# A change to a kernel

A Trainium2 kernel in raw Bass. Each change is traced through the code before it is run; then its result is given, and at the end why.

## The inputs

From the reference program:

~~~python
D_MODEL = 1024
BATCH = 1
SEQ = 256
DEPTH = 1
MOBA_HEADS = 8
HEAD_DIM = 64
MOBA_WIDTH = MOBA_HEADS * HEAD_DIM
MOBA_BLOCK = 256
MOBA_TOPK = 3
MOBA_Q_CHUNK = 32
ROPE_THETA = 500000.0
ROPE_DIM = HEAD_DIM // 4
RWKV_HEADS = 8
RWKV_WIDTH = RWKV_HEADS * HEAD_DIM
RWKV_DECAY_LORA = 64
RWKV_AAA_LORA = 64
RWKV_GATE_LORA = 128
RWKV_SHIFT_WIDTH = 3 * RWKV_WIDTH + RWKV_DECAY_LORA + RWKV_AAA_LORA + RWKV_GATE_LORA
GN_EPS = 64e-5
IN_SIZES = (MOBA_WIDTH, MOBA_WIDTH, MOBA_WIDTH, RWKV_SHIFT_WIDTH, 2 * D_MODEL)
IN_WIDTH = sum(IN_SIZES)
PEER_HEADS = 8
PEER_NKEYS = 128
PEER_EXPERTS = PEER_NKEYS * PEER_NKEYS
PEER_QDIM = 256
PEER_HALF = PEER_QDIM // 2
PEER_TOPK = 16
PEER_CHUNK = 128
RMS_EPS = 1e-6
NEG_INF = -1e30
NSA_HEADS = 8
NSA_KV_HEADS = 2
NSA_GROUP = NSA_HEADS // NSA_KV_HEADS
NSA_HEAD_DIM = 128
CMP_BLOCK = 32
CMP_STRIDE = 16
CMP_HIDDEN = 256
SEL_BLOCK = 64
SEL_TOPK = 16
WINDOW = 512
NSA_Q_BLOCK = 64
MLA_HEADS = 8
MLA_Q_RANK = 384
MLA_KV_RANK = 256
def setup_inputs(seed=0):
    out = dict(first_inputs(seed))
    for name, value in second_inputs(seed + 1).items():
        if name != "x":
            out[name + "_2"] = value
    return out
def setup_inputs(seed=0):
    import zlib
    import numpy as np
    out = dict(_drawn_inputs(seed))
    spreads = {}
    factors = {'b_ada': 3.548,
     'norm1_g': 5.045,
     'q_norm_g': 8.0,
     'k_norm_g': 8.0,
     'rwkv_w2': 6.459,
     'rwkv_k_k': 32.446,
     'rwkv_k_a': 4.026,
     'rwkv_ln_g': 22.42,
     'rwkv_ln_b': 58.282,
     'norm2_g': 3.846,
     'b_ada_2': 3.708,
     'attn_norm_2': 8.0,
     'ffn_norm_2': 14.9,
     'nsa_q_norm_2': 8.0,
     'nsa_kc_norm_2': 91.175,
     'nsa_ks_norm_2': 8.0,
     'nsa_kw_norm_2': 8.0,
     'cmp_k_pe_2': 5.174,
     'mla_cq_norm_2': 8.0,
     'mla_ckv_norm_2': 8.0,
     'mla_q_norm_2': 8.0,
     'mla_k_norm_2': 8.0,
     'b_conv_2': 33.562,
     'cmp_v_pe_2': 6.534}
    for name, (base, spread) in spreads.items():
        noise = np.random.default_rng([zlib.crc32(name.encode()), seed]).standard_normal(out[name].shape)
        drawn = base * np.exp(spread * noise) if base else spread * noise
        out[name] = __import__('jax').numpy.asarray(drawn.astype(out[name].dtype))
    for name, factor in factors.items():
        out[name] = (out[name] * factor).astype(out[name].dtype)
    return out
~~~

## The kernel

This version passes the check below. Parts that the changes do not touch are left out, as marked.

~~~python
from contextlib import ExitStack
import numpy as np
import concourse.bass as bass
from concourse import mybir
F32 = mybir.dt.float32
F32R = mybir.dt.float32r
I32 = mybir.dt.int32
U32 = mybir.dt.uint32
ALU = mybir.AluOpType
ACT = mybir.ActivationFunctionType
AX = mybir.AxisListType.X
P = 128
S = 256
D = 1024
KT = D // P
# ... lines 16 to 24 left out
NK = 128
# ... lines 26 to 28 left out
CB, CS = 32, 16
NCMP = S // CS - CB // CS + 1
MLH = 8
FT = 2816 // P
PHASES = [("w_in", 42), ("proj", 8), ("w_out", 8), ("wq", 16), ("peer", 2 * NK),
          ("w_in2", 43), ("uq", 6), ("uk", 4), ("uv", 4), ("cmp_k", 8), ("cmp_v", 8), ("cmp_w2", 1),
          ("w_o", 8), ("ffn", 3 * FT)]
FIRST = {}
_n = 0
for _name, _count in PHASES:
    FIRST[_name] = _n
    _n += _count
TILES = _n
COUNT = dict(PHASES)
WIDTH = {"cmp_w2": 512, "uq": 768, "uk": 512, "uv": 512}
RINGED = ["w_in", "proj", "w_out", "wq", "w_in2", "uq", "uk", "uv", "w_o"]
RING0 = {}
_n = 0
for _name in RINGED:
    RING0[_name] = _n
    _n += COUNT[_name]
SLOTS = 6
# ... lines 51 to 57 stand in the diff
AHALF = D // 2
COLS = [("norm1_g", 8), ("norm2_g", 8), ("attn_norm_2", 8), ("ffn_norm_2", 8),
        ("b_ada", 48), ("b_ada_2", 48), ("rwkv_mu", 14), ("rwkv_w0", 4), ("rwkv_a0", 4), ("rwkv_k_k", 4),
        ("rwkv_k_a", 4), ("rwkv_r_k", 4), ("rwkv_ln_g", 4), ("rwkv_ln_b", 4), ("q_norm_g", 1), ("k_norm_g", 1),
        ("nsa_q_norm_2", 1), ("nsa_ks_norm_2", 1), ("nsa_kw_norm_2", 1), ("nsa_kc_norm_2", 1),
# ... lines 63 to 88 left out
def shape_constants():
# ... lines 90 to 113 left out
    def table(width):
        half = width // 2
# ... lines 116 to 134 left out
def build_layer_pair(nc, a):
    with ExitStack() as ctx:
# ... lines 137 to 145 left out
        part = sb("part", [P, 4])
        mod2 = sb("mod2", [P, ADA * KT])
        with ExitStack() as plain:
            def plain_sb(name, shape):
                return plain.enter_context(nc.sbuf_tensor(name, shape, F32))
            wring = plain_sb("wring", [P, SLOTS, D])
# ... lines 152 to 164 left out
        def col(name, i=0, n=1):
            return cols[:, COL[name] + i:COL[name] + i + n]
# ... lines 167 to 176 left out
        zs = r0["zs"].rearrange("p (m t) -> p m t", m=14)
# ... lines 178 to 180 left out
        rA, _ = region(arena, 11776, [("qk", 2048), ("vtok", 1024), ("select1", NS1)])
# ... lines 182 to 184 left out
        qk = rA["qk"].rearrange("p (m t) -> p m t", m=8)
        vtok = rA["vtok"].rearrange("p (b f) -> p b f", b=TT)
        crow = rA["crow"]
        aring = rA["aring"].rearrange("p (s n) -> p s n", s=ASLOTS)
        zraw = arena[:, 7680:7680 + 14 * 257].rearrange("p (m t) -> p m t", m=14)
# ... lines 190 to 271 left out
        landed = [sem(f"landed{i}") for i in range(SLOTS)]
        tile_done = sem("tile_done")
        ring_free = sem("ring_free")
        alanded = [sem(f"alanded{i}") for i in range(ASLOTS)]
        ada_used = sem("ada_used")
# ... lines 277 to 281 left out
        half_landed, half_free, half_kept = sem("half_landed"), sem("half_free"), sem("half_kept")
        slot_of = lambda n: n % SLOTS
        count_at = lambda n: 16 * (n // SLOTS + 1)
        class Steps:
            def __init__(self, eng, s):
                self.eng, self.s, self.n = eng, s, 0
            def did(self, ins):
                ins.then_inc(self.s, 1)
                self.n += 1
                return self.n
            def settle(self):
                self.eng.wait_ge(self.s, self.n)
            def then(self, ins):
                self.did(ins)
                self.settle()
        def blocks(slot, k, width=128, at=0):
            return wring[:, slot, at + k * width:at + (k + 1) * width]
        def ring_tiles(pe, name, body):
            first, count, ring0 = FIRST[name], COUNT[name], RING0[name]
            def one(slot, bk, landing, ring_n):
                pe.wait_ge(landed[slot], landing)
                if ring_n is not None:
                    pe.wait_ge(ring_free, ring_n)
                body(slot, bank[bk]).then_inc(tile_done, 1)
# ... lines 306 to 321 left out
        def ring_tiles_split(pe, name, k0=None, k1=None):
# ... lines 323 to 325 left out
            def one(k, i=0):
                n = first + k
                pe.wait_ge(lo_ready, SLOTS * i + nth_split[n])
                pe.wait_ge(ring_free, SLOTS * i + (ring0 + k - BANKS + 1))
                split8(pe, bank[(ring0 + k) % BANKS][:, 0:S], n).then_inc(tile_done, 1)
# ... lines 331 to 341 left out
        def lo_phase(eng, name, k0=None, k1=None):
            k0 = SKIP.get(name, 0) if k0 is None else k0
            k1 = COUNT[name] if k1 is None else k1
            first, rounds = FIRST[name], (k1 - k0) // SLOTS
            with eng.Fori(0, rounds) as i:
                for n in range(first + k0, first + k0 + SLOTS):
                    tile_lo(eng, n, SLOTS * i + nth_split[n])
            for n in range(first + k0 + rounds * SLOTS, first + k1):
                tile_lo(eng, n, nth_split[n])
# ... lines 351 to 358 left out
        nth_split = {n: i + 1 for i, n in enumerate(split_tiles)}
        def act_hi(act, n, landing, used):
            act.wait_ge(landed[n % SLOTS], landing)
            if used is not None:
                act.wait_ge(tile_done, used)
            act.copy(whi[:, n % HSLOTS, :], wring[:, n % SLOTS, :]).then_inc(hi_ready, 1)
        def tile_lo(eng, n, upper):
            eng.wait_ge(hi_ready, upper)
            eng.tensor_tensor(wlo[:, n % SLOTS, :], wring[:, n % SLOTS, :], whi[:, n % HSLOTS, :].bitcast(F32),
                              ALU.subtract).then_inc(lo_ready, 1)
# ... lines 369 to 393 left out
        def tile_wait(eng, name, k):
            eng.wait_ge(tile_done, FIRST[name] + k + 1)
# ... lines 396 to 402 left out
        def norm_act(act, n, rt):
            act.wait_ge(ss_ready, n + 1)
            act.activation(rt, bank[3][:, 0:S], ACT.Sqrt, scale=1.0 / D, bias=col("eps")).then_inc(rt_ready, 1)
# ... lines 406 to 411 left out
        def norm_shift(dve, n, shift):
            for k in range(KT):
                dve.tensor_scalar(xn[:, k, :], xn[:, k, :], gsc[:, n, k:k + 1], modc(shift, k),
                                  ALU.mult, ALU.add).then_inc(xn_ready, 1)
# ... lines 416 to 419 left out
        def x_rest(eng, n):
            for k in range(0, KT, 2):
                eng.wait_ge(x_hi, KT * n + k + 2)
                eng.tensor_tensor(xlo[:, k:k + 2, :], xn[:, k:k + 2, :], xboth[:, k:k + 2, 0, :].bitcast(F32),
                                  ALU.subtract).then_inc(x_lo, 1)
# ... lines 425 to 438 left out
        def att_pe(pe, jobs):
# ... lines 440 to 448 left out
            def turn(j):
# ... lines 450 to 476 left out
        def att_act(act, jobs):
            def exps(j):
                n, buf = j["n"], j["buf"]
# ... lines 480 to 488 left out
            def copy(j):
                n, buf = j["n"], j["buf"]
# ... lines 491 to 500 left out
        def att_dve(dve, v, jobs):
            def maxima(j):
                n, buf, mask = j["n"], j["buf"], j["masks"][j["kind"]]
# ... lines 504 to 506 left out
                o, mx = (n % 2) * 384, buf["mx"][:, 4 * (n % 3):4 * (n % 3) + 4]
                for b, (at, w) in enumerate(spans(j)):
                    ins = dve.tensor_tensor_reduce(buf["sm"][:, o + at:o + at + w], bank[n % 2][:, at:at + w],
                                                   mask[:, at:at + w], j["scale"], -3e38,
                                                   ALU.add, ALU.max, mx[:, b:b + 1])
                v.then(ins)
                dve.tensor_scalar(mx[:, 2:4], mx[:, 0:2], -1.0, None, ALU.mult).then_inc(a_max, 1)
            def reciprocals(j):
# ... lines 515 to 518 left out
                s = j["buf"]["sm2"][:, 8 * (n % 3):8 * (n % 3) + 8]
                if j["gate"] is None:
                    dve.reciprocal(s[:, 4:6], s[:, 0:2]).then_inc(a_rec, 1)
                else:
                    v.then(dve.reciprocal(s[:, 2:4], s[:, 0:2]))
# ... lines 524 to 529 left out
        def att_pool(pool, jobs):
            for j in jobs:
                n, buf = j["n"], j["buf"]
                pool.wait_ge(a_rec, n + 1)
                o = (n % 3) * 384
# ... lines 535 to 541 stand in the diff
        qr = rM["qn"].rearrange("p (m t) -> p m t", m=8)
        moba_jobs = [dict(n=h, group=h, first=True, last=True, kind="causal", scale=MD ** -0.5, gate=None,
                          q=[qr[:, h // 2, :]], k=[kz[:, h, :]], M=128, buf=att1,
                          v=lambda b, h=h: vtok[:, b, (h // 2) * 128:(h // 2) * 128 + 128],
                          rows=(lo, hi)[h % 2], out=om[(lo, hi)[h % 2], h // 2, :], masks=dict(causal=c1["causal"]))
# ... lines 547 to 551 left out
        def sp_ada(sp):
            sp.dma_start(crow, a["crow"][0:1, :].to_broadcast([P, D])).then_inc(crow_loaded, 16)
            for t in range(2 * KT):
                if t == ASLOTS:
                    sp_loads(sp)
                if t >= ASLOTS:
# ... lines 558 to 583 stand in the diff
                sp.wait_ge(tile_done, freed)
                sp.dma_start(wring[:, slot, 0:w], a["w"][n][:, 0:w]).then_inc(landed[slot], 16)
            rounds = count // SLOTS if count >= 2 * SLOTS else 0
            if rounds:
                with sp.Fori(0, rounds) as i:
# ... lines 589 to 592 left out
        def sp_peer(sp):
            def tile(n, i=0):
                sp.wait_ge(tile_done, SLOTS * i + (n - SLOTS + 1))
                sp.dma_start(wring[:, n % SLOTS, :], a["w"][SLOTS * i + n]).then_inc(landed[n % SLOTS], 16)
            def half(u, i):
                sp.wait_ge(half_free, 3 * i + (u + 1))
                sp.dma_start(rG["half"], a["ada2"][3 * i + u]).then_inc(half_landed, 16)
            def back(j):
                if j < 3:
                    sp.wait_ge(h_stored[j % 3], 16 * ((EARLY - 1 - j % 3) // 3 + 1))
# ... lines 603 to 605 left out
            for n in range(P0, P0 + SLOTS):
                tile(n)
            for j in range(EARLY):
                sp.wait_ge(h_early, j + 1)
                sp.dma_start(spill[j], ge[:, j % 3, :]).then_inc(h_stored[j % 3], 16)
                tile(P0 + j + SLOTS)
            for j in range(3):
                back(j)
            for j in range(EARLY - 1):
# ... lines 615 to 631 stand in the diff
        def dve_ada(dve, n):
            dve.wait_ge(alanded[n % ASLOTS], 16 * (n // ASLOTS + 1))
            src = aring[:, n % ASLOTS, :]
            dve.tensor_tensor_reduce(src, src, crow, 1.0, 0.0, ALU.mult, ALU.add, mod[:, n:n + 1]).then_inc(ada_used, 1)
        def dve_add_bias(dve, v, lo_m, hi_m):
            v.then(dve.tensor_tensor(mod[:, lo_m:hi_m], mod[:, lo_m:hi_m],
                                     cols[:, COL["b_ada"] + lo_m:COL["b_ada"] + hi_m], ALU.add))
        def dve_gsc(dve, v, n):
            gain = ("norm1_g", "norm2_g", "attn_norm_2", "ffn_norm_2")[n]
            v.then(dve.scalar_tensor_tensor(gsc[:, n, :], modc(3 * n + 1, 0, KT), 1.0, col(gain, 0, KT),
                                            ALU.add, ALU.mult))
        def pe_w_in(pe):
            pe.wait_ge(xn_ready, KT)
            for t in range(4):
                pe.wait_ge(landed[t], 16)
                if t >= BANKS:
                    pe.wait_ge(ring_free, t - BANKS + 1)
                matmul8_tokens(pe, bank[t % BANKS], t).then_inc(tile_done, 1)
            pe.wait_ge(x_lo, 4)
            ring_tiles_split(pe, "w_in", 4, MB_SUMS_AT)
            pe_moba_sums(pe)
            ring_tiles_split(pe, "w_in", MB_SUMS_AT, MB_GIVE_AT)
            pe_moba_give(pe)
# ... lines 655 to 661 stand in the diff
                    act_hi_of(act, "w_in", t + 2)
                tile_wait(act, "w_in", t)
                bk = bank[t % BANKS]
                if t < 4:
                    ins = act.copy(vtok[:, :, t * 128:(t + 1) * 128], bk[:, 0:S].rearrange("p (b f) -> p b f", b=TT))
                elif t < 18:
                    ins = act.copy(zraw[:, t - 4, 1:257], bk[:, 0:S])
                elif t < 26:
                    ins = act.copy(qk[:, t - 18, :], bk[:, 0:S])
                else:
                    ins = act.activation(gates[:, t - 26, :], bk[:, 0:S], ACT.Sigmoid)
# ... lines 673 to 695 stand in the diff
            v.then(dve.tensor_scalar(ang, ang, col("rope_inv"), None, ALU.mult))
            v.then(dve.tensor_scalar(kf, ang, 1.0 / (2 * np.pi), 12582912.0, ALU.mult, ALU.add))
            v.then(dve.tensor_scalar(kf, kf, 12582912.0, None, ALU.subtract))
            rest = 2 * np.pi
            for bits in (6.28125, None, 0):
                if bits is None:
                    bits = float(np.float32(np.round(rest * 2 ** 20) / 2 ** 20))
                elif bits == 0:
                    bits = float(np.float32(rest))
                v.then(dve.scalar_tensor_tensor(ang, kf, -bits, ang, ALU.mult, ALU.add))
                rest -= bits
            v.then(dve.tensor_scalar(ang, ang, float(np.float32(3.1415925)), -float(np.float32(3.1415925)),
                                     ALU.min, ALU.max))
            v.then(dve.tensor_scalar(cs, ang, -1.0, None, ALU.mult))
            v.then(dve.tensor_tensor(cs, cs, ang, ALU.min))
            dve.tensor_scalar(cs, cs, float(np.pi / 2), None, ALU.add).then_inc(trig_arg, 1)
        def act_trig(act):
            act.wait_ge(trig_arg, 1)
            act.activation(rM["sin"], rM["ang"], ACT.Sin)
# ... lines 715 to 731 stand in the diff
            dve.wait_ge(mb_rot, 1)
            for g in range(4):
                ins = dve.tensor_tensor(msq.rearrange("p (m t) -> p m t", m=8)[:, 2 * g:2 * g + 2, :],
                                        bank[3 + g][:, :].rearrange("p (m t) -> p m t", m=2), over(rM["sin"], 2),
                                        ALU.mult)
            v.then(ins)
            dve.wait_ge(zk_clear, 1)
            dve.tensor_tensor(mqn[:, 0:1024], mt1[:, 0:1024], msq[:, 0:1024], ALU.add).then_inc(mb_q, 1)
            for h, r in enumerate((lo, hi)):
                dve.tensor_tensor(kz[r, h::2, :], mt1[r, 1024:2048].rearrange("p (m t) -> p m t", m=4),
# ... lines 742 to 748 stand in the diff
                    mm = pe.matmul(bank[3][32 * g:32 * g + 32, 0:S], c1["sum_pair"][:, 32 * r:32 * r + 32],
                                   msq[:, (2 * g + r) * S:(2 * g + r + 1) * S], start=(r == 0), stop=(r == 1))
            mm.then_inc(mb_ss, 1)
        def pe_moba_give(pe):
            pe.wait_ge(mb_inv, 1)
            for g in range(4):
                for r in range(2):
                    mm = pe.matmul(bank[3 + g][:, r * S:(r + 1) * S],
                                   c1["give_pair"][32 * g:32 * g + 32, 128 * r:128 * r + 128],
                                   mrt[32 * g:32 * g + 32, 0:S], start=True, stop=True)
# ... lines 759 to 764 left out
        def pe_moba(pe):
            pe.wait_ge(ring_free, COUNT["w_in"])
            pe.wait_ge(mb_q, 3)
            att_pe(pe, moba_jobs)
        def act_moba_roots(act):
            act.wait_ge(mb_ss, 1)
            act.activation(mrt[:, 0:S], bank[3][:, 0:S], ACT.Sqrt, scale=1.0 / MD, bias=col("eps")).then_inc(mb_rt, 1)
# ... lines 772 to 798 left out
        def act_rwkv(act):
# ... lines 800 to 802 left out
            act.activation(lora_in_t[:, 1, :], zs[:, 13, :], ACT.Sigmoid).then_inc(lora_in, 1)
# ... lines 804 to 832 left out
        def dve_rwkv(dve, v):
# ... lines 834 to 843 left out
            dve.tensor_tensor(cml, cum, lw, ALU.subtract).then_inc(rw_cum, 1)
# ... lines 845 to 860 left out
                dve.tensor_tensor(ARt[r, :, 1, c], sixteen(Pc)[r], sixteen(r0["zs"][:, 0:1024])[r], ALU.mult)
                dve.tensor_tensor(BD[r, 0, :, c], sixteen(kk)[r], sixteen(t1)[r], ALU.mult)
                dve.tensor_tensor(BD[r, 1, :, c], sixteen(r0["zs"][:, 1024:2048])[r], sixteen(rR["Pinv"])[r], ALU.mult)
                ins = dve.tensor_copy(BD[r, 2, :, c], sixteen(r0["zs"][:, 2048:3072])[r])
# ... lines 865 to 876 left out
            for q in range(4):
# ... lines 878 to 883 left out
                dve.tensor_tensor(TTm[:, s, :], TTm[:, s, :], over(ident, 4), ALU.add).then_inc(t_init, 1)
# ... lines 885 to 889 left out
            def update(n):
# ... lines 891 to 896 left out
                dve.tensor_tensor(TTm[:, s, :], TTm[:, s, :], quad(bank[6 + n % 2]), ALU.add).then_inc(t_new, 1)
# ... lines 898 to 1084 left out
        def dve_proj(dve, v):
            g2v = gates.rearrange("p (k m) t -> p k m t", k=2)
            for m in range(KT):
# ... lines 1088 to 1090 left out
                dve.tensor_tensor(mix1[:, m, :], mixt[:, m % 2, 0, :], mixt[:, m % 2, 1, :], ALU.add).then_inc(ring_free, 1)
        def pe_w_out(pe):
            pe.wait_ge(ring_free, RING0["w_out"])
            ring_tiles(pe, "w_out", lambda slot, bk: matmul8(pe, bk[:, 0:S], slot, mix1))
        def dve_residual(dve, name, vec):
            for m in range(KT):
# ... lines 1097 to 1099 left out
                ins.then_inc(ring_free, 1)
            dve.wait_ge(ring_free, RING0[name] + COUNT[name])
        sc_ready, sc_copied, pick_ready, t3_turned, t3_ready = (sem("sc_ready"), sem("sc_copied"), sem("pick_ready"),
                                                                sem("t3_turned"), sem("t3_ready"))
        gate_arg, gate_exp, iota_ready = sem("gate_arg"), sem("gate_exp"), sem("iota_ready")
# ... lines 1105 to 1111 left out
        def pe_route(pe):
            pe.wait_ge(x_lo, 8)
            ring_tiles_split(pe, "wq")
            pe.wait_ge(ring_free, RING0["wq"] + COUNT["wq"])
# ... lines 1116 to 1124 left out
        def act_route(act):
# ... lines 1126 to 1128 left out
            for t in range(COUNT["wq"]):
                act_hi_of(act, "wq", t + 2)
                tile_wait(act, "wq", t)
                act.copy(qp[:, t, :], ring_bank("wq", t)[:, 0:S]).then_inc(ring_free, 1)
            for n in range(NR // 4):
# ... lines 1134 to 1147 stand in the diff
        def pe_early(pe, j, k0=0, k1=KT):
            n = P0 + j
            if k0 == 0:
                pe.wait_ge(landed[n % SLOTS], count_at(n))
                if j >= 3:
# ... lines 1153 to 1155 left out
            if k1 == KT:
                mm.then_inc(tile_done, 1)
        def act_early(act, j):
            act.wait_ge(tile_done, P0 + j + 1)
            if j >= 3:
                act.wait_ge(h_stored[j % 3], 16 * (j // 3))
            act.activation(ge[:, j % 3, :], bank[j % 3][:, 0:S], ACT.Gelu).then_inc(h_early, 1)
# ... lines 1163 to 1167 left out
        def top16(dve, v, rows):
            for values, _, row, _ in rows:
                v.did(dve.max(values[:, 0:8], row))
            v.settle()
            for values, index, row, scratch in rows:
                v.did(dve.max_index(index[:, 0:8], values[:, 0:8], row))
                v.did(dve.match_replace(scratch, values[:, 0:8], row, -3e38))
            v.settle()
            for values, _, _, scratch in rows:
                v.did(dve.max(values[:, 8:16], scratch))
            v.settle()
            for values, index, _, scratch in rows:
                v.did(dve.max_index(index[:, 8:16], values[:, 8:16], scratch))
        def dve_route(dve, v):
# ... lines 1182 to 1196 left out
            dve.tensor_tensor(gate[:, :, :], best[:, :, :], best[:, :, 0:1].to_broadcast([P, NQ, PK]), ALU.subtract)\
               .then_inc(gate_arg, 1)
# ... lines 1199 to 1229 left out
        GROUPS = S // 4
        def dve_hot(dve):
            for n in range(GROUPS):
# ... lines 1233 to 1240 left out
        def early_beside(n):
            j, k = divmod(n, KT)
            return (TURN_AFTER + j, k) if TURN_AFTER + j < EARLY else None
        def pe_gates(pe):
            for n in range(GROUPS):
# ... lines 1246 to 1252 left out
                if early_beside(n):
                    j, k = early_beside(n)
                    pe_early(pe, j, k, k + 1)
        def act_gates(act):
            for n in range(GROUPS):
                act.wait_ge(g_ready, n + 1)
                act.copy(G[:, 4 * n:4 * n + 4, :], bank[3 + n % 4][:, :].rearrange("p (t j) -> p t j", t=4))\
# ... lines 1260 to 1270 stand in the diff
                mm = three(pe, accs[m], n, m, Whi[:, wb, :], Wlo[:, wb, :], first and m % 2 == 0, last,
                           skip_group_check=True)
            return mm
        tok_accs = [[bank[4 + 2 * b + f] for f in range(2)] for b in range(TT)]
# ... lines 1275 to 1285 left out
        def pe_peer(pe):
            def up(j, n, split, free):
# ... lines 1288 to 1290 left out
                wide8(pe, bank[j % 3][:, :], n).then_inc(tile_done, 1)
            def down(j, n, split, weighed, first=False, last=False):
                pe.wait_ge(lo_ready, split)
                pe.wait_ge(w_ready, weighed)
                down_tokens(pe, n, j % 3, first, last).then_inc(tile_done, 1)
            def turn(j, i=0, free=True):
                n, m = u_tile(j), v_tile(j - 1)
                up(j, n, 6 * i + nth_split[n], 3 * i + (j - EARLY - 2) if free else None)
                down(j - 1, m, 6 * i + nth_split[m], 3 * i + j)
            pe.wait_ge(g_copied, GROUPS)
            pe.wait_ge(h_early, EARLY)
            for j in range(EARLY - 1):
# ... lines 1303 to 1318 left out
        def act_peer(act):
# ... lines 1320 to 1322 left out
            def weigh(j, i=0):
                act.wait_ge(w_gated, 3 * i + (j + 1))
                if j >= 3:
                    act.wait_ge(tile_done, (6 * i if j >= EARLY else 0) + (v_tile(j - 3) + 1))
                act.copy(Whi[:, j % 3, :], ge[:, j % 3, :]).then_inc(w_hi, 1)
            def turn(j, i=0, free=True):
                n = u_tile(j)
                hi(n + 2, i)
                act.wait_ge(tile_done, 6 * i + (n + 1))
                act.wait_ge(w_ready, 3 * i + (j - 2))
                act.copy(ge[:, j % 3, :], bank[j % 3][:, S:2 * S]).then_inc(h_rest, 1)
                act.wait_ge(h_summed, 3 * i + (j - EARLY + 1))
# ... lines 1335 to 1341 left out
            act.activation(rG["crow2"], rG["crow2"], ACT.Silu).then_inc(half_free, 1)
            for j in range(EARLY):
                if j > 0:
                    hi(P0 + EARLY + j + 1)
                weigh(j)
            for j in range(EARLY, EARLY + 3):
                turn(j)
            with act.Fori(0, PEER_ROUNDS - 1) as i:
                for j in range(EARLY + 3, EARLY + 6):
                    turn(j, i)
            turn(NK - 1)
            act.wait_ge(tile_done, P0 + COUNT["peer"])
# ... lines 1354 to 1356 left out
        def dve_peer(dve, v):
            def lo(n, i=0):
                if n < P0 + COUNT["peer"]:
                    tile_lo(dve, n, 6 * i + nth_split[n])
            def lower(j, i=0):
                b = j % 3
                dve.wait_ge(w_hi, 3 * i + (j + 1))
                dve.tensor_tensor(Wlo[:, b, :], ge[:, b, :], Whi[:, b, :].bitcast(F32), ALU.subtract).then_inc(w_ready, 1)
            def turn(j, i=0):
                n, b = u_tile(j), j % 3
                lo(n + 2, i)
                dve.wait_ge(h_rest, 3 * i + (j - EARLY + 1))
                dve.tensor_tensor(ge[:, b, :], bank[j % 3][:, 0:S], ge[:, b, :], ALU.add).then_inc(h_summed, 1)
                dve.wait_ge(gelu_ready, 3 * i + (j - EARLY + 1))
                g = G[:, :, 3 * i + j] if j < NK - 1 else G[:, :, j]
                dve.tensor_tensor(ge[:, b, :], ge[:, b, :], g, ALU.mult).then_inc(w_gated, 1)
                lo(n + 3, i)
                lower(j, i)
            def half(u, i, second):
# ... lines 1376 to 1384 stand in the diff
                dve.tensor_tensor(ge[:, j % 3, :], ge[:, j % 3, :], G[:, :, j], ALU.mult).then_inc(w_gated, 1)
                if j == EARLY - 1:
# ... lines 1387 to 1398 stand in the diff
            dve_add_bias(dve, v, 6 * KT, 12 * KT)
            for n in (2, 3):
                dve_gsc(dve, v, n)
            dve.wait_ge(tile_done, FIRST["peer"] + COUNT["peer"])
# ... lines 1403 to 1405 left out
            for m in range(KT):
                if m % 2 == 0:
                    dve.wait_ge(tok_turned, m // 2 + 1)
                ins = dve.scalar_tensor_tensor(hT[:, m, :], bank[m // 2][:, (m % 2) * S:(m % 2 + 1) * S], modc(5, m),
                                               hT[:, m, :], ALU.mult, ALU.add)
# ... lines 1411 to 1413 left out
        def dve_add_accs(dve, vec):
            for m in range(KT):
                ins = dve.scalar_tensor_tensor(hT[:, m, :], accs[m], modc(vec, m), hT[:, m, :], ALU.mult, ALU.add)
# ... lines 1417 to 1421 left out
        def pe_w_in2(pe):
            pe.wait_ge(xn_ready, 3 * KT)
            first, ring0 = FIRST["w_in2"], RING0["w_in2"]
            for k in range(5):
                n, r = first + k, ring0 + k
                pe.wait_ge(landed[n % SLOTS], count_at(n))
                pe.wait_ge(ring_free, r - BANKS + 1)
                matmul8_tokens(pe, bank[r % BANKS], n % SLOTS).then_inc(tile_done, 1)
# ... lines 1430 to 1439 left out
        def act_w_in2(act):
            for k in range(43):
# ... lines 1442 to 1455 left out
                ins.then_inc(ring_free, 1)
# ... lines 1457 to 1470 left out
        def dve_nsa(dve, v):
            f = r2["F2"]
            dve.wait_ge(ring_free, RING0["w_in2"] + 27)
# ... lines 1474 to 1476 left out
            dve.reciprocal(r2["rs"][:, 0:S], r2["rs"][:, 0:S]).then_inc(n_inv, 1)
# ... lines 1478 to 1498 left out
            for i, pe_name in enumerate(("cmp_k_pe", "cmp_v_pe")):
                for g in range(NG):
                    src = F2[:, 12 + 2 * i + g, :]
                    for half in range(CB // CS):
                        part = src[:, half * CS:half * CS + NCMP * CS].rearrange("p (n l) -> p l n", l=CS)
# ... lines 1504 to 1506 left out
        def dve_compressed(dve, v):
            kt = r2["cmt"][0:NCMP, 0:256].rearrange("p (g f) -> p g f", g=NG)
            st8 = r2["kst"][0:NCMP, :]
            dve.wait_ge(tile_done, FIRST["cmp_w2"] + 1)
# ... lines 1511 to 1521 left out
            dve.tensor_scalar(r2["kcT"][:, 0:30], bank[7][:, 0:30], col("nsa_kc_norm_2"), None, ALU.mult).then_inc(cm_kc, 1)
            dve.wait_ge(ring_free, RING0["w_in2"] + 43)
# ... lines 1524 to 1558 left out
        def pe_compress(pe, i, name, t0, t1):
            if i == 0 and t0 == 0:
                pe.wait_ge(cm_x, 1)
                pe.wait_ge(ring_free, RING0["uv"] + COUNT["uv"])
            for t in range(t0, t1):
                n = FIRST[name] + t
                pe.wait_ge(landed[slot_of(n)], count_at(n))
# ... lines 1566 to 1569 left out
                mm.then_inc(tile_done, 1)
        def pe_compressed(pe):
            n = FIRST["cmp_w2"]
            pe.wait_ge(landed[slot_of(n)], count_at(n))
# ... lines 1574 to 1589 left out
            mm.then_inc(tile_done, 1)
# ... lines 1591 to 1595 left out
        def act_nsa_roots(act):
            act.wait_ge(n_ss, 1)
            act.activation(r2["rs"][:, 0:S], bank[3][:, 0:S], ACT.Sqrt, scale=1.0 / 128, bias=col("eps")).then_inc(n_rt, 1)
            act.wait_ge(c_ss, 1)
            for k, n in enumerate((3, 2)):
                act.activation(crs[:, k, :], bank[4 + k][:, 0:S], ACT.Sqrt, scale=1.0 / (n * 128),
                               bias=col("eps")).then_inc(c_rt, 1)
        def act_compressed(act):
            for i, name in enumerate(("cmp_k", "cmp_v")):
                act.wait_ge(tile_done, FIRST[name] + 8)
# ... lines 1606 to 1613 left out
            act.activation(r2["kst"][0:NCMP, 2:4], r2["kst"][0:NCMP, 0:2], ACT.Sqrt, scale=1.0 / 128,
                           bias=col("eps")[0:NCMP]).then_inc(cm_rt, 1)
# ... lines 1616 to 1627 left out
        def dve_mla(dve, v):
            v.then(dve.memset(kro[:, :, :], 0.0))
            dve.wait_ge(ring_free, RING0["uq"] + 6)
            dve.tensor_tensor(sq14[:, 0:12, :], qb[:, :, :], qb[:, :, :], ALU.mult).then_inc(l_sq, 1)
            dve.wait_ge(l_rt, 1)
            dve.reciprocal(r2["rs"][:, 0:S], r2["rs"][:, 0:S]).then_inc(l_inv, 1)
# ... lines 1634 to 1642 left out
            dve.tensor_scalar(krr, F2[:, 21, :], col("mla_k_rope"), None, ALU.mult).then_inc(l_q, 1)
# ... lines 1644 to 1654 left out
            dve.wait_ge(ring_free, RING0["uk"] + 4)
# ... lines 1656 to 1659 left out
            dve.reciprocal(r2["rs"][:, 0:S], r2["rs"][:, 0:S]).then_inc(l_inv, 1)
# ... lines 1661 to 1667 left out
            dve.wait_ge(ring_free, RING0["uv"] + 4)
# ... lines 1669 to 1672 left out
            dve.tensor_tensor(oA[:, :, :], oA[:, :, :], oB[:, :, :], ALU.add).then_inc(mix_ready, 1)
# ... lines 1674 to 1733 left out
        def act_mla(act):
            for t in range(6):
                tile_wait(act, "uq", t)
                act.copy(qb[:, 2 * t:2 * t + 2, :], ring_bank("uq", t)[:, :].rearrange("p (m t) -> p m t", m=2))\
                   .then_inc(ring_free, 1)
            for t in range(4):
                tile_wait(act, "uk", t)
                act.copy(kb[:, 2 * t:2 * t + 2, :], ring_bank("uk", t)[:, :].rearrange("p (m t) -> p m t", m=2))\
                   .then_inc(ring_free, 1)
            for t in range(4):
                tile_wait(act, "uv", t)
                act.copy(vb[:, :, 2 * t:2 * t + 2, :],
                         ring_bank("uv", t)[:, :].rearrange("p (b h f) -> p b h f", b=TT, h=2)).then_inc(ring_free, 1)
            for n in range(2):
# ... lines 1748 to 1750 left out
                act.activation(r2["rs"][:, 0:S], bank[3][:, 0:S], ACT.Sqrt, scale=1.0 / 192,
                               bias=col("eps")).then_inc(l_rt, 1)
# ... lines 1753 to 1764 left out
        def pe_ffn(pe):
            pe.wait_ge(x_lo, 16)
            def up(f, i):
                for k in range(2):
                    n = up_tile(f) + k
                    pe.wait_ge(lo_ready, 6 * i + nth_split[n])
                    if k == 0 and f >= 2:
                        pe.wait_ge(f_z, 2 * i + (f - 1))
                    split8(pe, bank[f % 2][:, k * S:(k + 1) * S], n).then_inc(tile_done, 1)
            def down(f, i, first=False, last=False):
                n = down_tile(f)
                pe.wait_ge(lo_ready, 6 * i + nth_split[n])
                pe.wait_ge(f_w, 2 * i + (f + 1))
                down8(pe, n, f % 2, first, last).then_inc(tile_done, 1)
# ... lines 1779 to 1786 left out
        def act_ffn(act):
            def z(f, i):
                act.wait_ge(tile_done, 6 * i + (up_tile(f) + 2))
# ... lines 1790 to 1800 left out
            def turn(f, i=0):
# ... lines 1802 to 1820 left out
        def dve_ffn(dve, v):
# ... lines 1822 to 1826 left out
            def one(f, i):
# ... lines 1828 to 1855 left out
                if f >= 2:
                    dve.wait_ge(tile_done, 6 * i + (down_tile(f - 2) + 1))
# ... lines 1858 to 1860 left out
                dve.tensor_tensor(Wlo[:, b, :], Wf[:, b, :], Whi[:, b, :].bitcast(F32), ALU.subtract).then_inc(f_w, 1)
# ... lines 1862 to 1870 left out
            dve.wait_ge(tile_done, TILES)
# ... lines 1872 to 1929 left out
        def _(dve):
            v = Steps(dve, vdone)
            dve.wait_ge(crow_ready, 1)
            for n in range(2 * KT):
                if n == ASLOTS:
                    dve.wait_ge(loaded, 64)
                    norm_squares(dve, sq0)
                if n == 2 * KT - 4:
                    norm_scale(dve, v, 0, rtn[0])
                dve_ada(dve, n)
            dve.wait_ge(ada_used, 2 * KT)
# ... lines 1941 to 1957 stand in the diff
            dve_residual(dve, "w_out", 2)
            norm_squares(dve, nsq[1])
            norm_scale(dve, v, 1, rtn[1])
            norm_shift(dve, 1, 3)
            x_rest(dve, 1)
            lo_phase(dve, "wq")
# ... lines 1964 to 1969 left out
            x_rest(dve, 2)
            lo_phase(dve, "w_in2", SKIP["w_in2"], 27)
# ... lines 1972 to 1975 left out
            norm_scale(dve, v, 3, rtn[3])
            norm_shift(dve, 3, 9)
            x_rest(dve, 3)
            dve_ffn(dve, v)
# ... lines 1980 to 1986 stand in the diff
            pool.wait_ge(lo_ready, nth_split[FIRST["w_in2"] + 26])
            lo_phase(pool, "w_in2", 27)
            att_pool(pool, nsa_jobs + mla_jobs)
def column_tiles(w):
    k, n = w.shape
    return w.reshape(k // 128, 128, n // 128, 128).transpose(2, 1, 0, 3).reshape(n // 128, 128, k)
def pack_weights(x):
    w = np.zeros((TILES, 128, D), np.float32)
    def put(name, tiles, at=0):
        first = FIRST[name] + at
        w[first:first + len(tiles), :, :tiles.shape[2]] = tiles
    w_in = x["w_in"][0]
    put("w_in", column_tiles(np.concatenate([w_in[:, 1024:1536], w_in[:, 1536:3328], w_in[:, 0:1024], w_in[:, 3328:]], 1)))
# ... lines 2000 to 2002 left out
    u = x["peer_u"][0].reshape(NK, NK, KT, 128).transpose(1, 3, 2, 0).reshape(NK, 128, D)
    v = x["peer_v"][0].reshape(NK, NK, D).transpose(1, 0, 2)
    p0 = FIRST["peer"]
    e = EARLY
    w[p0:p0 + e] = u[:e]
    w[p0 + e:p0 + 2 * e - 1] = v[:e - 1]
    w[p0 + 2 * e - 1:p0 + 2 * NK - 1:2] = u[e:]
    w[p0 + 2 * e:p0 + 2 * NK - 1:2] = v[e - 1:-1]
    w[p0 + 2 * NK - 1] = v[-1]
# ... lines 2012 to 2034 left out
def pack_columns(x):
# ... lines 2036 to 2040 left out
    part = {n: turned(x[n]) for n, k in COLS if n in x and x[n].size == 128 * k}
# ... lines 2042 to 2051 left out
def lay_out(x):
    x = {k: np.asarray(v) for k, v in x.items()}
    keep, const1, const2 = shape_constants()
    ada = np.ascontiguousarray(x["w_ada"][0].T.reshape(6 * KT, 128, D))
# ... lines 2056 to 2078 left out
~~~

## The check

Each version is built for the chip and then run in the instruction-level simulator with its race detector on. The run must end, and the outputs must be finite and agree with the reference within bounds. A version can fail by a data race, a semaphore race, a deadlock, NaN or inf, wrong values, a read of memory that it has not written, or a refusal by the build. The simulator fills memory that was never written with NaN and refuses most reads of bytes that still belong to an earlier tile.

## Change 1, to the kernel above

~~~diff
--- before.py
+++ after.py
@@ -51,7 +51,7 @@
 BANKS = 3
 HSLOTS = 3
 SPLIT = ["w_in", "wq", "peer", "w_in2", "ffn"]
-EARLY = 31
+EARLY = 34
 SKIP = {"w_in": 4, "w_in2": 5, "peer": EARLY}
 ADA = 12
 ASLOTS = 4
@@ -535,7 +535,7 @@
                 for b, (at, w) in enumerate(spans(j)):
                     p = buf["pe"][:, o + at:o + at + w]
                     f = 8 * (n % 3) + 4 + b
-                    ins = pool.tensor_scalar(p, p, buf["sm2"][:, f:f + 1], None, ALU.mult)
+                    ins = pool.tensor_scalar(p, p, buf["sm2"][:, f:f + 1], 1.0, ALU.mult, ALU.mult)
                 ins.then_inc(a_prob, 1)
         all_rows, lo, hi = slice(0, 128), slice(0, 64), slice(64, 128)
         kz = rM["kz"].rearrange("p (h t) -> p h t", h=MH)
@@ -558,26 +558,29 @@
                     sp.wait_ge(ada_used, t - ASLOTS + 1)
                 sp.dma_start(aring[:, t % ASLOTS, :], a["ada"][t]).then_inc(alanded[t % ASLOTS], 16)
         def sp_w_in(sp):
-            def tile(t, i=0):
-                sp.wait_ge(tile_done, 12 * i + (t - SLOTS + 1))
-                sp.dma_start(wring[:, t % SLOTS, :], a["w"][12 * i + t]).then_inc(landed[t % SLOTS], 16)
-            def ada(n, i=0):
-                sp.wait_ge(ada_used, 12 * i + (n - ASLOTS + 1))
-                sp.dma_start(aring[:, n % ASLOTS, :], a["ada"][12 * i + n]).then_inc(alanded[n % ASLOTS], 16)
-            rest = 6 * KT - 2 * KT
+            def tile(t):
+                sp.wait_ge(tile_done, t - SLOTS + 1)
+                sp.dma_start(wring[:, t % SLOTS, :], a["w"][t]).then_inc(landed[t % SLOTS], 16)
+            def ada(n):
+                sp.wait_ge(ada_used, n - ASLOTS + 1)
+                sp.dma_start(aring[:, n % ASLOTS, :], a["ada"][n]).then_inc(alanded[n % ASLOTS], 16)
             for t in range(SLOTS):
                 sp.dma_start(wring[:, t, :], a["w"][t]).then_inc(landed[t], 16)
             sp.dma_start(r0["const1"], a["const1"][:, 0:NC1]).then_inc(c1_loaded, 16)
             sp.dma_start(rA["select1"], a["const1"][:, NC1:NC1 + NS1]).then_inc(c1_loaded, 16)
-            turn = 12
-            with sp.Fori(0, rest // turn) as i:
-                for u in range(turn):
-                    tile(SLOTS + u, i)
-                    ada(2 * KT + u, i)
-            for k in range(rest // turn * turn, COUNT["w_in"] - SLOTS):
-                tile(SLOTS + k)
-                if k < rest:
-                    ada(2 * KT + k)
+            for k in range(4, ADA_AHEAD + 4):
+                for n in ada_at(k):
+                    ada(n)
+            for k in range(4, 42):
+                if k + 2 < COUNT["w_in"]:
+                    tile(k + 2)
+                for n in ada_at(k + ADA_AHEAD):
+                    ada(n)
+        Z_TURNS = range(7, 21)
+        ADA_TURNS = [k for k in range(4, 42) if not (k in Z_TURNS[2:] and k % 2)]
+        ADA_AHEAD = 3
+        def ada_at(k):
+            return [2 * KT + ADA_TURNS.index(k)] if k in ADA_TURNS else []
         def sp_weights(sp, name, skip=0):
             first, count, w = FIRST[name] + skip, COUNT[name] - skip, WIDTH.get(name, D)
             def one(slot, n, freed):
@@ -615,17 +618,19 @@
                 if j + 3 < EARLY:
                     back(j + 3)
                 tile(v_tile(j) + SLOTS)
-            first, end = u_tile(EARLY), PEER_ROUNDS - 1
-            half(0, 0)
+                if j + 2 in LONE_HALVES:
+                    half(LONE_HALVES.index(j + 2), 0)
+            first, end, lone = u_tile(EARLY), PEER_ROUNDS - 1, len(LONE_HALVES)
+            half(lone, 0)
             with sp.Fori(0, end) as i:
                 for u in range(SLOTS):
                     tile(first + SLOTS + u, i)
                     if u % 2:
-                        half(u // 2 + 1, i)
+                        half(lone + u // 2 + 1, i)
             for n in range(first + SLOTS * (end + 1), P0 + 2 * NK):
                 tile(n)
                 if n >= P0 + 2 * NK - 2:
-                    half(3 * end + n - (P0 + 2 * NK - 2) + 1, 0)
+                    half(lone + 3 * end + n - (P0 + 2 * NK - 2) + 1, 0)
         def act_head(act):
             act.wait_ge(crow_loaded, 16)
             act.activation(crow, crow, ACT.Silu).then_inc(crow_ready, 1)
@@ -655,7 +660,7 @@
             ring_tiles_split(pe, "w_in", MB_GIVE_AT, MB_ROT_AT)
             pe_moba_turn(pe)
             ring_tiles_split(pe, "w_in", MB_ROT_AT, 42)
-        MB_SUMS_AT, MB_GIVE_AT, MB_ROT_AT = 31, 37, 40
+        MB_SUMS_AT, MB_GIVE_AT, MB_ROT_AT = 33, 37, 41
         def act_w_in(act):
             for t in range(42):
                 if t + 2 >= SKIP["w_in"]:
@@ -673,23 +678,19 @@
                 ins.then_inc(ring_free, 1)
                 if t == MB_SUMS_AT - 1:
                     act_moba_roots(act)
-        def pool_w_in(pool):
-            x_rest(pool, 0)
-            lo_phase(pool, "w_in")
         mb_sq, mb_ss, mb_rt, mb_qn, mb_rot, mb_q = (sem("mb_sq"), sem("mb_ss"), sem("mb_rt"), sem("mb_qn"),
                                                     sem("mb_rot"), sem("mb_q"))
         mb_inv, mb_given = sem("mb_inv"), sem("mb_given")
         trig_arg, trig = sem("trig_arg"), sem("trig")
         zk_clear = sem("zk_clear")
         msq, mrt, mqn, mt1 = rM["sq"], rM["rt"], rM["qn"], rM["t1"]
-        def dve_shift(dve, v):
-            dve.wait_ge(ring_free, 18)
-            v.then(dve.memset(zraw[:, :, 0:1], 0.0))
-            v.then(dve.tensor_tensor(zs[:, :, :], zraw[:, :, 0:S], zraw[:, :, 1:S + 1], ALU.subtract))
-            for m in range(14):
-                ins = dve.scalar_tensor_tensor(zs[:, m, :], zs[:, m, :], col("rwkv_mu", m), zraw[:, m, 1:S + 1],
-                                               ALU.mult, ALU.add)
-            v.then(ins)
+        def dve_shift_start(dve, v):
+            v.did(dve.memset(zraw[:, :, 0:1], 0.0))
+        def dve_shift(dve, v, m):
+            dve.wait_ge(ring_free, 4 + m + 1)
+            v.then(dve.tensor_tensor(zs[:, m, :], zraw[:, m, 0:S], zraw[:, m, 1:S + 1], ALU.subtract))
+            v.did(dve.scalar_tensor_tensor(zs[:, m, :], zs[:, m, :], col("rwkv_mu", m), zraw[:, m, 1:S + 1],
+                                           ALU.mult, ALU.add))
         def dve_trig(dve, v):
             ang, kf, sn, cs = rM["ang"], rM["kf"], rM["sin"], rM["cos"]
             v.then(dve.tensor_copy(ang, posi))
@@ -715,17 +716,40 @@
             act.activation(rM["cos"], rM["cos"], ACT.Sin).then_inc(trig, 1)
         def pool_moba(pool):
             pool.memset(rM["kz"], 0.0).then_inc(zk_clear, 1)
-        SHIFT_AT, MOBA_AT = 34, 42
-        def dve_moba_start(dve, v):
-            dve.wait_ge(ring_free, 26)
-            dve.tensor_tensor(msq, rA["qk"], rA["qk"], ALU.mult).then_inc(mb_sq, 1)
-            dve_trig(dve, v)
-        def dve_moba(dve, v):
+        def dve_w_in(dve, v):
+            x_rest(dve, 0)
+            dve_shift_start(dve, v)
+            v.settle()
+            for k in range(4, 42):
+                n = FIRST["w_in"] + k
+                tile_lo(dve, n, nth_split[n])
+                if k in Z_TURNS:
+                    dve_shift(dve, v, k - 7)
+                for n in ada_at(k):
+                    dve_ada(dve, n)
+                if k in (29, 30):
+                    h = k - 29
+                    dve.wait_ge(ring_free, 22 + 4 * h)
+                    dve.tensor_tensor(msq[:, 1024 * h:1024 * h + 1024], rA["qk"][:, 1024 * h:1024 * h + 1024],
+                                      rA["qk"][:, 1024 * h:1024 * h + 1024], ALU.mult).then_inc(mb_sq, 1)
+                if k == 32:
+                    dve_trig(dve, v)
+                if k == 36:
+                    dve.wait_ge(mb_rt, 1)
+                    dve.reciprocal(mrt[:, 0:S], mrt[:, 0:S]).then_inc(mb_inv, 1)
+                if k == 39:
+                    dve_moba_given(dve)
+            v.settle()
+            dve.wait_ge(ada_used, 6 * KT)
+            dve_add_bias(dve, v, 2 * KT, 6 * KT)
+            dve_gsc(dve, v, 1)
+        def dve_moba_given(dve):
             for g in range(4):
                 dve.wait_ge(mb_given, g + 1)
                 dve.scalar_tensor_tensor(mqn[:, 512 * g:512 * g + 512], rA["qk"][:, 512 * g:512 * g + 512],
                                          col(("q_norm_g", "k_norm_g")[g // 2]), bank[3 + g][:, :],
                                          ALU.mult, ALU.mult).then_inc(mb_qn, 1)
+        def dve_moba(dve, v):
             dve.wait_ge(mb_qn, 4)
             dve.wait_ge(trig, 1)
             v.then(dve.tensor_tensor(mt1.rearrange("p (m t) -> p m t", m=8), qr[:, :, :], over(rM["cos"], 8), ALU.mult))
@@ -742,7 +766,7 @@
                                   msq[r, 1024:2048].rearrange("p (m t) -> p m t", m=4), ALU.add).then_inc(mb_q, 1)
             att_dve(dve, v, moba_jobs)
         def pe_moba_sums(pe):
-            pe.wait_ge(mb_sq, 1)
+            pe.wait_ge(mb_sq, 2)
             pe.wait_ge(c1_loaded, 32)
             for r in range(2):
                 for g in range(4):
@@ -1134,14 +1158,13 @@
                 act.wait_ge(sc_ready, n + 1)
                 act.copy(sc[:, 4 * n:4 * n + 4, :], bank[3 + n % 4][:, :].rearrange("p (r n) -> p r n", r=4))\
                    .then_inc(sc_copied, 1)
-            act.wait_ge(gate_arg, 1)
             for j in range(0, EXP_AFTER):
                 act_early(act, j)
             act.wait_ge(gate_arg, 1)
             act.activation(rK["gate"], rK["gate"], ACT.Exp).then_inc(gate_exp, 1)
             for j in range(EXP_AFTER, TURN_AFTER):
                 act_early(act, j)
-        EXP_AFTER, TURN_AFTER = 21, 25
+        EXP_AFTER, TURN_AFTER = 19, 26
         h_early = sem("h_early")
         h_stored = [sem(f"h_stored{i}") for i in range(3)]
         h_back = [sem(f"h_back{i}") for i in range(3)]
@@ -1260,11 +1283,14 @@
                    .then_inc(g_copied, 1)
                 if n and early_beside(n - 1) and early_beside(n - 1)[1] == KT - 1:
                     act_early(act, early_beside(n - 1)[0])
+            if early_beside(GROUPS - 1):
+                act_early(act, EARLY - 1)
         P0 = FIRST["peer"]
         u_tile = lambda j: P0 + (j if j < EARLY else 2 * j - 1)
         v_tile = lambda j: P0 + (EARLY + j if j < EARLY - 1 else 2 * j + 2 if j < NK - 1 else 2 * NK - 1)
         PEER_ROUNDS = (NK - 1 - EARLY) // 3
-        assert 3 * PEER_ROUNDS == NK - 1 - EARLY == 2 * 6 * KT
+        LONE_HALVES = (12, 18, 24)
+        assert 3 * PEER_ROUNDS == NK - 1 - EARLY == 2 * 6 * KT - len(LONE_HALVES)
         accs = [bank[4 + m // 2][:, (m % 2) * S:(m % 2 + 1) * S] for m in range(KT)]
         def down8(pe, n, wb, first, last):
             for m in range(KT):
@@ -1376,9 +1402,9 @@
                 dve.wait_ge(half_landed, 48 * i + 16 * (u + 1))
                 c = rG["crow2"][:, AHALF:] if second else rG["crow2"][:, :AHALF]
                 dve.tensor_tensor_reduce(rG["half"], rG["half"], c, 1.0, 0.0, ALU.mult, ALU.add,
-                                         part[:, u:u + 1]).then_inc(half_free, 1)
+                                         part[:, u % 3:u % 3 + 1]).then_inc(half_free, 1)
                 dve.wait_ge(half_free, 3 * i + (u + 2))
-                dve.tensor_copy(mod2[:, bass.ds(3 * i + u, 1)], part[:, u:u + 1]).then_inc(half_kept, 1)
+                dve.tensor_copy(mod2[:, bass.ds(3 * i + u, 1)], part[:, u % 3:u % 3 + 1]).then_inc(half_kept, 1)
             dve.wait_ge(g_copied, GROUPS)
             for j in range(EARLY):
                 dve.wait_ge(h_back[j % 3], 16 * (j // 3 + 1))
@@ -1387,12 +1413,15 @@
                     lo(u_tile(EARLY))
                 lo(v_tile(j))
                 lower(j)
-            halves = 2 * 6 * KT
-            for start, end in ((0, PEER_ROUNDS // 2), (PEER_ROUNDS // 2, PEER_ROUNDS)):
+                if j in LONE_HALVES:
+                    half(LONE_HALVES.index(j), 0, False)
+            halves, lone = 2 * 6 * KT, len(LONE_HALVES)
+            switch = (6 * KT - lone) // 3
+            for start, end in ((0, switch), (switch, PEER_ROUNDS)):
                 with dve.Fori(start, end) as i:
                     for j in range(EARLY, EARLY + 3):
                         turn(j, i)
-                        half(j - EARLY, i, start > 0)
+                        half(lone + j - EARLY, i, start > 0)
             turn(NK - 1)
             dve.wait_ge(half_kept, halves)
             v.then(dve.tensor_tensor(mod[:, 6 * KT:], mod2[:, 0:6 * KT], mod2[:, 6 * KT:], ALU.add))
@@ -1941,17 +1970,7 @@
             dve_add_bias(dve, v, 0, 2 * KT)
             dve_gsc(dve, v, 0)
             norm_shift(dve, 0, 0)
-            for n in range(2 * KT, 6 * KT):
-                if n == SHIFT_AT:
-                    dve_shift(dve, v)
-                if n == MOBA_AT:
-                    dve_moba_start(dve, v)
-                dve_ada(dve, n)
-            dve.wait_ge(mb_rt, 1)
-            dve.reciprocal(mrt[:, 0:S], mrt[:, 0:S]).then_inc(mb_inv, 1)
-            dve.wait_ge(ada_used, 6 * KT)
-            dve_add_bias(dve, v, 2 * KT, 6 * KT)
-            dve_gsc(dve, v, 1)
+            dve_w_in(dve, v)
             dve_moba(dve, v)
             dve_rwkv(dve, v)
             dve_proj(dve, v)
@@ -1980,7 +1999,6 @@
         @block.gpsimd
         def _(pool):
             pool_moba(pool)
-            pool_w_in(pool)
             att_pool(pool, moba_jobs)
             pool_rwkv(pool)
             pool_route(pool)
~~~

### Trace

1. Hunks in order.
   - `EARLY` 31→34.
   - Pool's probability scale gains `1.0, ALU.mult`.
   - `sp_w_in` is unrolled with `ada_at`, `ADA_TURNS`, `ADA_AHEAD`.
   - `half` DMAs are added inside the early loop through `LONE_HALVES`.
   - `MB_SUMS_AT` and `MB_ROT_AT` move to 33 and 41.
   - `pool_w_in` goes; `dve_w_in` takes `x_rest`, lo tiles, shift, ada, squares, trig, reciprocal and `mqn`.
   - `pe_moba_sums` waits for `mb_sq` 2.
   - `act_route` drops one `gate_arg` wait; 21/25 become 19/26.
   - `act_gates` gains a last `act_early`.
   - Assertion, `part` index, `switch` and the main queues follow.

2. Pool operand: p·s·1.0 leaves the value unchanged. `sm2` and `pe` remain its operands, and the new immediate is not PSUM. Nothing further arises.

3. Ada schedule. `Z_TURNS[2:]` is 9..20, whose odd members 9, 11, 13, 15, 17, 19 are dropped from 38 turns. That leaves 32 = 6·8−16, so n runs 16..47. SP first issues n=16, 17, 18 (waits `ada_used` 13, 14, 15), then at k=4 tile 6 (wait `tile_done` 1) and n=19 (wait 16). The last tile is 41 at k=39 (wait 36); ada 47 is issued at k=38. Slot n%4 is refilled only after n−4 was used, and `alanded` is awaited at 16·(n//4+1). Four slots suffice.

4. Could SP and DVE block each other? At SP turn k the ada of turn k+3 needs the use of one four entries back, at DVE turn k−1 or earlier. DVE turn k−1 needs tile k−1, issued at SP turn k−3. ACT issues `hi(k-1)` at t=k−3 after finishing t=k−4, and PE needs lo k−4 for that. No cycle appears.

5. Lo tiles on DVE. `tile_lo` waits `hi_ready`, which follows `landed`, which follows SP's `tile_done` n−5; PE has therefore left `wlo[n%6]`. PE waits `lo_ready`. `x_rest(dve, 0)` reads `xn` written by DVE itself. Is that a stale read? ACT's `x_hi` is awaited, and ACT splits the finished `xn`; this carries the completion back to DVE. PE takes tiles 0..3 without lo, so waiting for `x_lo` 4 after them does not block the start.

6. Shift. m=0 at k=7 waits `ring_free` 5, ACT's t=4; m=6 at k=13 waits 11; m=13 at k=20 waits 18, t=17. DVE has already passed `hi_ready` for k, which ACT increments at t=k−2 after copying t=k−3, so the wait is met. The memset of column 0 is settled before the loop, and each subtract is settled before the multiply-add. The last multiply-add is settled by `dve_trig` at k=32. The earlier memset could matter only if a live buffer lay at `zraw` column 0; the region list is left out.

7. MoBA squares. k=29 waits `ring_free` 22 (t=21, `qk` 0..3), k=30 waits 26 (t=25, `qk` 4..7). 1024 columns are four heads' pairs of 256, so each half matches. `mb_sq` reaches 2; PE waits 2 after tile 32, whose lo comes after both. No shortage of increments exists.

8. Roots, give, turn. ACT does the root after t=32. DVE at k=36 has seen `hi` 36, issued by ACT at t=34, hence after the root. PE asks for `mb_inv` after tile 36, whose lo precedes the reciprocal on DVE, and the reciprocal needs nothing later from PE. At k=39 `mb_given` 4 comes after tile 36; PE's turn after tile 40 needs `mb_qn` from k=39. Bank 3 passes ACT → DVE → PE through `mb_rt`, `mb_inv`; banks 3..6 return through `mb_qn`. The new `mqn` time still has two ada loads pending (turns 40, 41). `mqn` against `aring` cannot be compared, since `rM` offsets are left out. After the loop, `v.settle()`, `ada_used` 48 and the bias precede `dve_moba`.

9. Peer indices. P0=74. `u_tile(34)`=P0+67, `v_tile(0)`=P0+34, `v_tile(32)`=P0+66. SP's first part ends at P0+39, its second at P0+72; the loop of 30 rounds covers P0+73..P0+252, the tail 253, 254, 255. `pack_weights` puts u[34] at P0+67 too. Stores per slot are 12, 11, 11, matching (33−r)//3+1. `PEER_ROUNDS`=31, and 93 = 93 = 96−3.

10. Halves. SP issues 0, 1, 2 at j=10, 16, 22, DVE consumes at 12, 18, 24. Half 1 waits `half_free` 2, raised by DVE at j=12; DVE needs back(12), issued at SP j=9, and v tile 12, issued at j=6. That order holds. Half 3 follows the loop; rounds bring 4..93, the tail 94 and 95. DVE: lone 0..2, then 3i+u with u=3..5: 3..47 for i<15, 48..95 for 15..30. `switch`=(48−3)//3=15, so `second` flips exactly at 48. `part` index u%3 stays in 0..2. Before index q, `half_free` is 1+q; the copy waits q+2, correct. `half_kept` reaches 96. Could the early DMA hit live bytes in `half`? It waits for ACT's Silu, which follows `act_gates`, the same gate as before.

11. Early tiles beside gates. 64 groups give j=26..33 with k 0..7. ACT does 26 at n=8, 32 at n=56, and 33 after the loop. PE's `h_early` 34 is therefore met. The exact reuse wait in `pe_early` is left out, but for j=33 at n=56 gelu 30 was done at n=40, so a three-bank rotation is free. SP loads P0+33 after `h_early` 28, done before.

12. Removed `gate_arg` wait. ACT now writes `ge[:, j%3]` for j=0..18 while DVE may still search the scores. Is something of the route in `ge`? Neither placement is printed. The bank side is closed: `act_early` waits `tile_done`, route scores use banks 3..6, and `qp` copies precede on ACT. The Exp still has its own `gate_arg` wait, and ACT reaches it after tiles that need no DVE result as far as printed.

13. Forecast. Counts, slots and orders close throughout. The riskiest access is the gelu into `ge` before `gate_arg`, ordered against SP through `h_stored`, with placement unseen; next is `mqn` at k=39, closed on its banks by `mb_given`. No printed line yields a failure, so a pass is expected.

Verdict before the run: it passes the check (chance of passing: 77 in 100).

### Result

The version passed the check. It also gave the right result on a Trainium2 chip.

## Why change 1 passed

A near version deadlocked:

~~~text
DeadlockException: Deadlock detected!
simulate(): machine quiescent with 18 timeline(s) still parked — deadlock:
  core 0 I-10736: parked on SemWait { wait: SyncWait { sync_type: semaphore, id: 130, ant_name: Some("lo_ready"), wait_mode: sem_ge_imm, wait_value: Some(298), wait_reg: None }, receive_overhead_ns: 8 }
  core 0 I-3479: parked on SemWait { wait: SyncWait { sync_type: semaphore, id: 206, ant_name: Some("h_early"), wait_mode: sem_ge_imm, wait_value: Some(34), wait_reg: None }, receive_overhead_ns: 12 }
[cut]
~~~

From that version to this one:

~~~diff
--- before.py
+++ after.py
@@ -1284,4 +1284,6 @@
                 if n and early_beside(n - 1) and early_beside(n - 1)[1] == KT - 1:
                     act_early(act, early_beside(n - 1)[0])
+            if early_beside(GROUPS - 1):
+                act_early(act, EARLY - 1)
         P0 = FIRST["peer"]
         u_tile = lambda j: P0 + (j if j < EARLY else 2 * j - 1)
~~~

The easiest place to break was the count of early tiles turned beside the gate groups. `EARLY` is 34 and `TURN_AFTER` is 26, so `early_beside` hands out 8 tiles of `KT` = 8 steps. That is 64 steps, exactly `GROUPS`. Before the change, 31 and 25 gave 48 steps, so the last gelu was issued inside `act_gates` at n = 48.

Inside the loop `act_early` is called only when `early_beside(n - 1)` has k = 7. Tile 33 gets k = 7 at n = 63, which would need a turn n = 64 that does not exist. The added lines `if early_beside(GROUPS - 1):` and `act_early(act, EARLY - 1)` issue that gelu after the loop and raise `h_early` from 33 to 34.

The near version lacks only these lines. Two printed waits need 34: the last trip of SP's early loop, `sp.wait_ge(h_early, j + 1)`, and `pe.wait_ge(h_early, EARLY)`. I-3479, parked on `h_early` 34, is likely one of them. I-10736 is likely a downstream victim: 38 + 16 + 222 + 22 = 298 is Pool's `nth_split[FIRST["w_in2"] + 26]`.

The rule comes from the code and the message: a semaphore wait needs increments that add up to its value.

The trace in hindsight. The forecast was right. Step 11 decided it: 64 groups give j = 26..33, and tile 33 is done "after the loop", so `h_early` reaches 34. It did not set out that the loop alone stops at 33. Left-out lines limited step 6 (region list), step 8 (`rM` offsets against `aring`), step 11 (reuse wait in `pe_early`) and step 12 (placement of `ge`). The simulator pass shows no fault there under its checks, including the gelus issued before `gate_arg`. The chip run separately gave the right result, which does not prove that no overlap exists.

To carry over. When a loop issues an item's closing instruction one turn after its last step, and a constant changes how many items fit, check whether the last item now ends on the final turn and compare the semaphore's total with its largest wait.
